# A change to a kernel

A Trainium2 kernel in Tile. Each change is traced through the code before it is run; then its result is given, and at the end why.

## The inputs

From the reference program:

~~~python
D_MODEL = 2048
BATCH = 1
SEQ = 512
DEPTH = 1
D_MIX = D_MODEL
NSA_WIDTH = D_MIX // 2
NSA_HEAD_DIM = 64
NSA_HEADS = NSA_WIDTH // NSA_HEAD_DIM
NSA_KV_HEADS = 4
NSA_GROUP = NSA_HEADS // NSA_KV_HEADS
NSA_KV_WIDTH = NSA_KV_HEADS * NSA_HEAD_DIM
CMP_BLOCK = 32
CMP_STRIDE = 16
CMP_HIDDEN = 4 * NSA_HEAD_DIM
SEL_BLOCK = 64
SEL_TOP = 8
SEL_BONUS = 1.0e4
WINDOW = 512
Q_BLOCK = 128
HGRN_WIDTH = D_MIX - NSA_WIDTH
HGRN_HEAD_DIM = 128
HGRN_HEADS = HGRN_WIDTH // HGRN_HEAD_DIM
HGRN_CHUNK = 64
EPS = 1e-6
NEG_INF = -1e30
IN_SPLITS = [NSA_WIDTH] + [NSA_KV_WIDTH] * 6 + [3 * NSA_HEADS, NSA_WIDTH] + [HGRN_WIDTH] * 4
D_IN = sum(IN_SPLITS)
kernel_name = "hymba_nsa_hgrn2_layer"
_drawn_inputs = setup_inputs
def setup_inputs(seed: int = 0) -> dict:
    key = jax.random.key(seed)
    ks = jax.random.split(key, 16)
    nrm = lambda k, shape, s: jax.random.normal(k, shape, dtype=jnp.float32) * s
    gain = lambda k, shape: 1.0 + nrm(k, shape, 0.02)
    return {
        "x": nrm(ks[0], (BATCH, SEQ, D_MODEL), 1.0),
        "norm_in": gain(ks[1], (DEPTH, D_MODEL)),
        "w_in": nrm(ks[2], (DEPTH, D_MODEL, D_IN), D_MODEL ** -0.5),
        "cmp_pe_k": nrm(ks[3], (DEPTH, CMP_BLOCK, NSA_HEAD_DIM), 0.1),
        "cmp_w1_k": nrm(ks[4], (DEPTH, CMP_BLOCK * NSA_HEAD_DIM, CMP_HIDDEN), (CMP_BLOCK * NSA_HEAD_DIM) ** -0.5),
        "cmp_w2_k": nrm(ks[5], (DEPTH, CMP_HIDDEN, NSA_HEAD_DIM), CMP_HIDDEN ** -0.5),
        "cmp_pe_v": nrm(ks[6], (DEPTH, CMP_BLOCK, NSA_HEAD_DIM), 0.1),
        "cmp_w1_v": nrm(ks[7], (DEPTH, CMP_BLOCK * NSA_HEAD_DIM, CMP_HIDDEN), (CMP_BLOCK * NSA_HEAD_DIM) ** -0.5),
        "cmp_w2_v": nrm(ks[8], (DEPTH, CMP_HIDDEN, NSA_HEAD_DIM), CMP_HIDDEN ** -0.5),
        "lower_bounds": nrm(ks[9], (DEPTH + 1, HGRN_WIDTH), 0.1),
        "nsa_out_norm": gain(ks[10], (DEPTH, NSA_WIDTH)),
        "hgrn_out_norm": gain(ks[11], (DEPTH, HGRN_WIDTH)),
        "w_out": nrm(ks[12], (DEPTH, D_MIX, D_MODEL), D_MIX ** -0.5),
        "final_norm": gain(ks[13], (D_MODEL,)),
    }
def setup_inputs(seed=0):
    import zlib
    import numpy as np
    out = dict(_drawn_inputs(seed))
    spreads = {}
    factors = {'norm_in': 2.769,
     'cmp_pe_k': 8.0,
     'nsa_out_norm': 32.608,
     'hgrn_out_norm': 31.459,
     'final_norm': 7.692,
     'cmp_pe_v': 4.57}
    for name, (base, spread) in spreads.items():
        noise = np.random.default_rng([zlib.crc32(name.encode()), seed]).standard_normal(out[name].shape)
        drawn = base * np.exp(spread * noise) if base else spread * noise
        out[name] = __import__('jax').numpy.asarray(drawn.astype(out[name].dtype))
    for name, factor in factors.items():
        out[name] = (out[name] * factor).astype(out[name].dtype)
    return out
~~~

## The kernel

This version passes the check below. Parts that the changes do not touch are left out, as marked.

~~~python
from contextlib import ExitStack
import numpy as np
import concourse.bass as bass
import concourse.tile as tile
from concourse import mybir
from concourse._compat import with_exitstack
from concourse.masks import make_identity
FP32 = mybir.dt.float32
F32R = mybir.dt.float32r
I32 = mybir.dt.int32
AF = mybir.ActivationFunctionType
ALU = mybir.AluOpType
AX = mybir.AxisListType
P = 128
S = 512
D = 2048
NT = S // P
NK = D // P
HEADS = 16
GROUPS = 4
DH = 64
HH = 8
EPS = 1e-6
BIG = 1e30
WCOLS = 1024
WBUF = 10
NSLAB = 38
PJ = 4
AHEAD = 2
FILL = (62, 62.5, 62, 41)
KWB = 4
EVA = "AD"
C_Q, C_KC, C_VC, C_KS, C_VS, C_KW, C_VW, C_GT, C_ZA = 0, 1024, 1280, 1536, 1792, 2048, 2304, 2560, 2608
C_QH, C_FH, C_IH, C_ZH = 3632, 4656, 5680, 6704
@with_exitstack
def hymba_layer(ctx: ExitStack, tc: tile.TileContext, x, norm_in, w_in, pe_k, w1_k, w2_k,
                pe_v, w1_v, w2_v, lower_bounds, nsa_norm, hgrn_norm, w_out, final_norm, out):
    nc = tc.nc
    x2 = x.rearrange("b t d -> (b t) d")
    out2 = out.rearrange("b t d -> (b t) d")
    w_in2 = w_in.rearrange("l d c -> (l d) c")
    w_out2 = w_out.rearrange("l d c -> (l d) c")
    const = ctx.enter_context(tc.tile_pool(name="const", bufs=1))
    big = ctx.enter_context(tc.tile_pool(name="big", bufs=1))
    slab = ctx.enter_context(tc.tile_pool(name="slab", bufs=NSLAB))
    small = ctx.enter_context(tc.tile_pool(name="small", bufs=2))
    psum = ctx.enter_context(tc.tile_pool(name="psum", bufs=1, space=bass.MemoryType.PSUM))
    cnt = [0, 0]
    def nm(s):
        cnt[0] += 1
        return f"{s}_{cnt[0]}"
    def sl(dt=FP32):
        return slab.tile([P, 512], dt, name=nm("s"), tag="s")
    def b8(tag, dt=FP32):
        return big.tile([P, 2048], dt, name=nm(tag), tag=tag, bufs=1)
    def b4(tag, bufs, dt=FP32):
        return big.tile([P, WCOLS], dt, name=nm(tag), tag=tag, bufs=bufs)
    def pj():
        return psum.tile([P, 512], FP32, name=nm("pj"), tag="pj", bufs=PJ)
    def ps_lp():
        return psum.tile([P, 512], FP32, name=nm("lp"), tag="lp", bufs=2)
    def ps_tp():
        return psum.tile([P, 512], FP32, name=nm("tp"), tag="tp", bufs=1)
    def ps_ot():
        return psum.tile([P, 512], FP32, name=nm("ot"), tag="ot", bufs=1)
    def sm(n, tag, dt=FP32, bufs=2):
        return small.tile([P, n], dt, name=nm(tag), tag=tag, bufs=bufs)
    def run(*gens):
        st = [[g, t, 0.0] for g, t in gens]
        while st:
            e = min(st, key=lambda e: e[2] / e[1])
            try:
                c = next(e[0])
                e[2] = max([o[2] / o[1] for o in st if o is not e]) * e[1] + 1e-6 if c is None else e[2] + c
            except StopIteration:
                st.remove(e)
    def chain(*gens):
        for g in gens:
            yield from g
    def upto(gen, cost):
        while cost > 0:
            c = next(gen, None)
            if c is None:
                return
            cost -= c
            yield c
    ident = const.tile([P, P], FP32, name="ident")
    make_identity(nc, ident)
    def rsqrt(ss, n, inv, tag, bufs=2):
        a = sm(n, tag + "a", bufs=bufs)
        nc.vector.tensor_scalar(a, ss, inv, EPS, ALU.mult, ALU.add)
        yi = sm(n, tag + "i", I32, bufs=bufs)
        nc.vector.tensor_scalar(yi, a.bitcast(I32), 1, None, ALU.logical_shift_right)
        nc.vector.tensor_scalar(yi, yi, -1, 0x5F3759DF, ALU.mult, ALU.add)
        y = yi.bitcast(FP32)
        t = sm(n, tag + "t", bufs=bufs)
        for _ in range(3):
            nc.vector.tensor_tensor(t, y, y, ALU.mult)
            nc.vector.tensor_tensor(t, t, a, ALU.mult)
            nc.vector.tensor_scalar(t, t, -0.5, 1.5, ALU.mult, ALU.add)
            nc.vector.tensor_tensor(y, y, t, ALU.mult)
        return y
    warm = const.tile([1, 1], FP32, name="warm")
    nc.vector.memset(warm, 0.0)
    nc.scalar.activation(warm, warm, AF.Exp)
    rows_g = const.tile([16, P], FP32, name="rows_g")
    nc.sync.dma_start(out=rows_g, in_=norm_in.rearrange("l (k d) -> (l k) d", d=P))
    def load_raw(src, k0, kt, c0, c, eng=None):
        raw = b4("w", WBUF)[:, 0:kt * c].rearrange("p (k c) -> p k c", k=kt)
        (eng or nc.sync).dma_start(out=raw, in_=src[k0 * P:(k0 + kt) * P, c0:c0 + c].rearrange("(k p) c -> p k c", p=P))
        return raw
    FIRST = ((0, 2), (2, 2), (4, 4), (8, 4), (12, 4))
    xt, first_w = [], []
# ... lines 114 to 124 left out
    rows = const.tile([64, P], FP32, name="rows")
    for r0, src in ((0, lower_bounds.rearrange("l (h d) -> (l h) d", d=P)),
                    (16, pe_k.rearrange("l (u i) d -> (l u) (i d)", i=2)),
                    (32, pe_v.rearrange("l (u i) d -> (l u) (i d)", i=2)),
                    (48, nsa_norm.rearrange("l (h d) -> (l h) d", d=P)),
                    (56, hgrn_norm.rearrange("l (h d) -> (l h) d", d=P))):
# ... lines 131 to 133 left out
    col = const.tile([P, 80], FP32, name="col")
# ... lines 135 to 140 left out
    def split(src_ps, g, hi, lo):
        nc.scalar.mul(hi, src_ps, g)
        nc.vector.scalar_tensor_tensor(lo, src_ps, g, hi.bitcast(FP32), ALU.mult, ALU.subtract)
    def x_turn(c):
        k0, kt = FIRST[c]
        for k in range(kt):
            kk = k0 + k
            tps = (ps_lp, ps_tp, pj, ps_lp, ps_ot, pj)[kk % 6]()
            for t in range(NT):
                nc.tensor.transpose(tps[:, t * P:(t + 1) * P], xt[c][t][:, k * P:(k + 1) * P], ident)
            split(tps, col[:, kk:kk + 1], hT[0][kk], hT[1][kk])
    ss_in = const.tile([P, NT, 5], FP32, name="ss_in")
    def x_squares(c):
        n = FIRST[c][1] * P
        for t in range(NT):
            junk = sl()
            nc.scalar.activation(junk[:, 0:n], xt[c][t], AF.Square, accum_out=ss_in[:, t, c:c + 1])
    rs = const.tile([P, 2, NT], FP32, name="rs")
    rs_bc = const.tile([P, 512], FP32, name="rs_bc")
    def x_norm():
        ss = sm(NT, "ss")
        nc.vector.tensor_reduce(ss, ss_in, AX.X, ALU.add)
        nc.vector.tensor_copy(rs[:, 0, :], rsqrt(ss, NT, 1.0 / D, "rx"))
        nc.vector.tensor_scalar(rs[:, 1, :], rs[:, 0, :], 0.5, None, ALU.mult)
        bp = ps_tp()
        for t in range(NT):
            nc.tensor.transpose(bp[:, t * P:(t + 1) * P], rs[:, 0, t:t + 1].broadcast_to([P, P]), ident)
        nc.scalar.copy(rs_bc, bp)
    lbt = const.tile([P, 4, 8], FP32, name="lbt")
# ... lines 170 to 185 left out
    dist = const.tile([P, 512], FP32, name="dist")
    nc.gpsimd.iota(dist, pattern=[[-1, 512]], base=384, channel_multiplier=1,
                   allow_small_or_imprecise_dtypes=True)
    mbias = const.tile([P, 512], FP32, name="mbias")
# ... lines 190 to 192 left out
    distc = const.tile([P, NT, 32], FP32, name="distc")
    nc.gpsimd.iota(distc, pattern=[[P, NT], [-16, 32]], base=-31, channel_multiplier=1,
                   allow_small_or_imprecise_dtypes=True)
    maskc = const.tile([P, NT, 32], FP32, name="maskc")
# ... lines 197 to 199 left out
    keepc = const.tile([P, NT, 32], FP32, name="keepc")
# ... lines 201 to 204 left out
    hmask = const.tile([P, 8, 128], I32, name="hmask")
    for m in hmf:
        nc.gpsimd.memset(m, 1.0)
    def window(v, h, step, lo, width):
        nc.gpsimd.affine_select(out=v, in_=v, pattern=[[0, 2], [-step, P // step], [0, h]], compare_op=ALU.is_ge,
                                fill=0.0, base=-lo, channel_multiplier=1)
        nc.gpsimd.affine_select(out=v, in_=v, pattern=[[0, 2], [step, P // step], [0, h]], compare_op=ALU.is_ge,
                                fill=0.0, base=lo + width - 1, channel_multiplier=-1)
# ... lines 213 to 216 left out
    for i in range(2):
        nc.gpsimd.tensor_copy(hmask[:, 4 * i:4 * i + 4, :].rearrange("p a b -> p (a b)"), hmf[i])
    def load_w(src, k0, kt, c0, c, wt=None, raw=None):
        if raw is None:
            raw = load_raw(src, k0, kt, c0, c)
        if wt is None:
            wt = (b4("w", WBUF, F32R), b4("w", WBUF, F32R))
        hi, lo = [w[:, 0:kt * c].rearrange("p (k c) -> p k c", k=kt) for w in wt]
        nc.scalar.copy(hi, raw)
        nc.vector.tensor_tensor(lo, raw, hi.bitcast(FP32), ALU.subtract)
        return hi, lo
# ... lines 228 to 230 left out
        def prepare(c):
            w = load_w(w_in2, FIRST[c][0], FIRST[c][1], C_KC, 256, raw=first_w[c])
            x_turn(c)
            return w
# ... lines 235 to 249 left out
    def proj_fm(acc, c0, c):
# ... lines 251 to 254 left out
        for k0 in range(0, NK, kt):
            hi, lo = load_w(w_in2, k0, kt, c0, c)
            for j in range(n):
                for k in range(kt):
# ... lines 259 to 264 left out
                    if k % 4 == 3 or k == kt - 1:
                        yield mm * (k % 4 + 1)
    def proj_tm(acc, src, aT, c0, c, done=None):
        kt = WCOLS // c
        acc += [pj() for _ in range(NT)]
        mm = 0.215 * 3 * c / 512
        groups = [[(k0, min(kt, NK - k0))] for k0 in range(0, NK, kt)]
        if len(groups) > 2:
            groups[-2:] = [groups[-2] + groups[-1]]
        for gr in groups:
            end = sum(gr[-1])
            while end > len(aT[0]):
                yield None
            ws = [load_w(src, k0, n, c0, c) for k0, n in gr]
            for t in range(NT):
                o = acc[t][:, 0:c]
                for (k0, n), (hi, lo) in zip(gr, ws):
                    for k in range(n):
                        kk = k0 + k
                        ah, al = aT[0][kk][:, t * P:(t + 1) * P], aT[1][kk][:, t * P:(t + 1) * P]
                        nc.tensor.matmul(o, ah, hi[:, k, :], start=kk == 0, stop=False)
                        nc.tensor.matmul(o, al, hi[:, k, :], start=False, stop=False)
                        nc.tensor.matmul(o, ah, lo[:, k, :], start=False, stop=kk == NK - 1)
                if done is not None and end == NK:
                    done(t, acc[t])
                yield mm * (end - gr[0][0])
    kc_hi = const.tile([P, P], F32R, name="kc_hi")
    kc_lo = const.tile([P, P], F32R, name="kc_lo")
# ... lines 293 to 317 left out
    def compress(blk, w1, w2, is_k):
        w1h = []
        for u0 in range(0, 16, 4):
            w = b4("w", WBUF).rearrange("p (u c) -> p u c", u=4)
            nc.sync.dma_start(out=w, in_=w1[0, u0 * P:(u0 + 4) * P, :].rearrange("(u p) c -> p u c", p=P))
            w1h.append(w)
            if u0 == 0:
                w2t = sl()[:, 0:256].rearrange("p (f a d) -> p f a d", f=2, a=2)
                for a in range(2 if is_k else 1):
                    nc.sync.dma_start(out=w2t[:, :, a, :], in_=w2[0].rearrange("(f p) d -> p f d", p=P))
                h1p = [ps_lp(), ps_lp()]
            for u in range(u0, u0 + 4):
                for hf in range(2):
                    nc.tensor.matmul(h1p[hf][:, 0:P], w[:, u % 4, hf * P:(hf + 1) * P],
                                     blk[u // 4][:, (u % 4) * P:(u % 4 + 1) * P], start=u == 0, stop=u == 15)
            yield 1.7
        h1 = sl()
        a, b = h1[:, 0:256], h1[:, 256:512]
        for hf in range(2):
            nc.scalar.copy(a[:, hf * P:(hf + 1) * P], h1p[hf][:, 0:P])
        nc.vector.tensor_tensor(b, a, a, ALU.mult)
        nc.vector.tensor_scalar(b, b, 0.044715, 1.0, ALU.mult, ALU.add)
        nc.vector.tensor_tensor(b, b, a, ALU.mult)
        nc.scalar.activation(b, b, AF.Tanh, scale=float(np.sqrt(2.0 / np.pi)))
        nc.vector.scalar_tensor_tensor(b, b, 1.0, a, ALU.add, ALU.mult)
        yield 1.0
        cp = ps_tp()
        if is_k:
            for hf in range(2):
                nc.tensor.matmul(cp[:, 0:P], w2t[:, hf].rearrange("p a d -> p (a d)"), b[:, hf * P:(hf + 1) * P],
                                 start=hf == 0, stop=hf == 1)
            nc.scalar.mul(kc_hi, cp[:, 0:P], 0.5)
            nc.vector.scalar_tensor_tensor(kc_lo, cp[:, 0:P], 0.5, kc_hi.bitcast(FP32), ALU.mult, ALU.subtract)
        else:
            br = [sl(), sl()]
            for hf in range(2):
                nc.scalar.copy(br[hf].rearrange("p (g r n) -> p g r n", g=4, r=4),
                               b[:, hf * P:(hf + 1) * P].rearrange("p (g n) -> p g n", g=4).unsqueeze(2)
                               .broadcast_to([P, 4, 4, 32]))
            yield 0.5
            for g in range(4):
                for hf in range(2):
                    nc.tensor.matmul(cp[:, g * DH:(g + 1) * DH], br[hf][:, g * P:(g + 1) * P], w2t[:, hf, 0, :],
                                     start=hf == 0, stop=hf == 1)
            for r in range(4):
                pr = slice(r * 32, (r + 1) * 32)
                for i in range(2):
                    dst = vc_bd[i].rearrange("p (g c) -> p g c", g=2)[pr, :, r * DH:(r + 1) * DH]
                    src = cp[pr, i * P:(i + 1) * P].rearrange("p (g d) -> p g d", g=2)
                    if i:
                        nc.vector.tensor_scalar(dst, src, 0.5, None, ALU.mult)
                    else:
                        nc.scalar.mul(dst, src, 0.5)
        yield 0.5
    def split_dma(acc_ps, scale, dsts):
        f, hi, lo = sl(), sl(F32R), sl(F32R)
        nc.vector.scalar_tensor_tensor(f, acc_ps, scale, rs_bc, ALU.mult, ALU.mult)
        nc.scalar.copy(hi, f)
        nc.vector.tensor_tensor(lo, f, hi.bitcast(FP32), ALU.subtract)
        for dst, half_, part, half in dsts:
            src = (hi, lo)[part]
            nc.sync.dma_start(out=dst[half_ * 64:half_ * 64 + 64, :].bitcast(FP32),
                              in_=src[half * 64:half * 64 + 64, :].bitcast(FP32))
    kd = [[None, None] for _ in range(GROUPS)]
    q2 = [None] * HEADS
    def make_kd(g2, b):
        acc = []
        yield from proj_fm(acc, (C_KS, C_KW)[b] + g2 * P, P)
        if b == 0:
            t = [sl(F32R) for _ in range(4)]
            v = t
        else:
            t = [small.tile([P, 544], F32R, name=nm("kw"), tag="kw", bufs=KWB) for _ in range(4)]
            v = [a[:, 32:544] for a in t]
            for i in range(4):
                g = 2 * g2 + i // 2
                src = (kc_hi, kc_lo)[i % 2]
                nc.gpsimd.tensor_copy(t[i][:, 0:32], src[:, g * 32:(g + 1) * 32].bitcast(FP32))
        split_dma(acc[0], 1.0, [(v[0], 0, 0, 0), (v[0], 1, 0, 0), (v[1], 0, 1, 0), (v[1], 1, 1, 0),
                                (v[2], 0, 0, 1), (v[2], 1, 0, 1), (v[3], 0, 1, 1), (v[3], 1, 1, 1)])
        kd[2 * g2][b], kd[2 * g2 + 1][b] = t[0:2], t[2:4]
    def make_q(p):
        acc = []
        yield from proj_fm(acc, C_Q + p * P, P)
        qe, qo = sl(F32R), sl(F32R)
        split_dma(acc[0], -DH ** -0.5, [(qe, 0, 0, 0), (qe, 1, 1, 0), (qo, 0, 0, 1), (qo, 1, 1, 1)])
        q2[2 * p], q2[2 * p + 1] = qe, qo
    v_tok = [sl() for _ in range(NT)]
    gates = const.tile([P, NT, 48], FP32, name="gates")
    def vs_done(t, acc):
        nc.scalar.mul(v_tok[t][:, 0:256], acc[:, 0:256], rs[:, 0, t:t + 1])
    def vw_done(t, acc):
        nc.scalar.mul(v_tok[t][:, 256:512], acc[:, 0:256], rs[:, 0, t:t + 1])
        nc.scalar.activation(gates[:, t, :], acc[:, 256:304], AF.Tanh, scale=rs[:, 1, t:t + 1])
        nc.vector.tensor_scalar(gates[:, t, :], gates[:, t, :], 0.5, 0.5, ALU.mult, ALU.add)
    o_nsa = [None] * 8
    ycs = {}
    def slope(h):
        return float(np.float32(2.0 ** (-8.0 * (h + 1) / 16)))
    def head_setup(h):
        g, r = h // 4, h % 4
        if h % 2 == 0:
            o_nsa[h // 2] = sl()
        if r == 0:
            ycs[g] = sl()
        yv = ycs[g].rearrange("p (i r n) -> p i r n", i=4, r=4)[:, :, r, :]
        nc.gpsimd.tensor_scalar(yv, distc, slope(h), None, ALU.mult)
        nc.gpsimd.tensor_tensor(yv, yv, maskc, ALU.add)
        bias = sl()
        nc.vector.scalar_tensor_tensor(bias, dist, slope(h), mbias, ALU.mult, ALU.add)
        return {"h": h, "yv": yv, "bias": bias, "ls": sm(8, "ls", bufs=3), "pt": [[None] * 3 for _ in range(2)]}
    def scores(e, i, b):
        h, yv = e["h"], e["yv"]
        n = (i + 1) * P
        qs = q2[h][:, i * P:(i + 1) * P]
        kh, kl = kd[h // 4][b]
        lp = ps_lp()
        w = 32 if b == 1 and i < 3 else 0
        f = 0 if b == 0 or i < 3 else 32
        nc.tensor.matmul(lp[:, 0:n + w], qs, kh[:, f:f + n + w], start=True, stop=False)
        nc.tensor.matmul(lp[:, 0:n + w], qs, kl[:, f:f + n + w], start=False, stop=True)
        if b == 1 and i == 0:
            q3 = q2[h][:, 3 * P:4 * P]
            nc.tensor.matmul(lp[:, 160:192], q3, kh[:, 0:32], start=True, stop=False)
            nc.tensor.matmul(lp[:, 160:192], q3, kl[:, 0:32], start=False, stop=True)
        y = sl()
        mn = sm(1, "mn", bufs=6)
        nc.vector.tensor_tensor_reduce(out=y[:, 0:n], in0=e["bias"][:, 384 - i * P:512], in1=lp[:, w:w + n],
                                       scale=1.0, scalar=3e38, op0=ALU.add, op1=ALU.min, accum_out=mn)
        if b == 1 and i == 0:
            nc.vector.tensor_tensor(yv[:, 0:4:3, :], yv[:, 0:4:3, :],
                                    lp[:, 0:320].rearrange("p (a c) -> p a c", a=2)[:, :, 0:32], ALU.add)
        elif w:
            nc.vector.tensor_tensor(yv[:, i, :], yv[:, i, :], lp[:, 0:32], ALU.add)
        nc.scalar.activation(y[:, 0:n], y[:, 0:n], AF.Exp, bias=mn, scale=-1.0,
                             accum_out=e["ls"][:, 2 * i + b:2 * i + b + 1])
        return y
    def flip(e, i, b, y):
        n = (i + 1) * P
        pt = e["pt"]
        tps = pj()
        for j in range(i + 1):
            nc.tensor.transpose(tps[:, j * P:(j + 1) * P], y[:, j * P:(j + 1) * P], ident)
        if i % 2 == 0:
            for c in range(1 + i // 2):
                pt[b][i // 2 + c] = sl()
        pa_, pb_, pc_ = pt[b]
        if i == 0:
            parts = [(pa_[:, 0:P], tps[:, 0:P])]
        elif i == 1:
            parts = [(pa_[:, P:3 * P], tps[:, 0:2 * P])]
        else:
            q0 = (i - 2) * P
            parts = [(pb_.rearrange("p (j c) -> p j c", j=2)[:, :, q0:q0 + P],
                      tps[:, 0:2 * P].rearrange("p (j c) -> p j c", j=2)),
                     (pc_[:, q0:q0 + (i - 1) * P], tps[:, 2 * P:n])]
        for dst, src in parts:
            cnt[1] += 1
            if EVA[cnt[1] % len(EVA)] == "A":
                nc.scalar.copy(dst, src)
            else:
                nc.vector.tensor_copy(dst, src)
    def weigh(e, i):
        g = e["h"] // 4
        if i == 1:
            e["ot"] = ps_ot()
            steps = [(0, 0, 0, 2), (1, 0, 2, 1)]
        else:
            steps = [(0, 1, 0, 2), (1, 1, 2, 2), (2, 2, 0, 2), (3, 2, 2, 1)]
        for j, pi, o0, w in steps:
            q0 = (i + 1 - w) * P
            for b in range(2):
                nc.tensor.matmul(e["ot"][b * 64:(b + 1) * 64, q0:(i + 1) * P],
                                 v_tok[j][:, b * 256 + g * DH:b * 256 + (g + 1) * DH],
                                 e["pt"][b][pi][:, o0 * P:(o0 + w) * P], start=j == 0, stop=j == i,
                                 skip_group_check=True)
    def head_out(e):
        h, ls = e["h"], e["ls"]
        ots = sl()
        nc.scalar.copy(ots, e["ot"])
        nc.vector.reciprocal(ls, ls)
        lsv = ls.rearrange("p (i b) -> p i b", b=2)
        nc.vector.tensor_tensor(lsv, lsv, gates[:, :, 3 * h + 1:3 * h + 3], ALU.mult)
        yield 0.1
        otk = ps_tp()
        for i in range(NT):
            nc.tensor.transpose(otk[:, i * P:(i + 1) * P], ots[:, i * P:(i + 1) * P], ident)
        tmp = sl()
        nc.vector.tensor_tensor(tmp.rearrange("p (a d) -> p a d", d=DH), otk.rearrange("p (a d) -> p a d", d=DH),
                                ls.unsqueeze(2).broadcast_to([P, 8, DH]), ALU.mult)
        t4 = tmp.rearrange("p (i b d) -> p i b d", i=4, b=2)
        oc = o_nsa[h // 2].rearrange("p (i r d) -> p i r d", i=4, r=2)[:, :, h % 2, :]
        nc.gpsimd.tensor_tensor(oc, t4[:, :, 0, :], t4[:, :, 1, :], ALU.add)
        yield 0.5
    def attention():
        units = [(h, i, b) for h in range(HEADS) for i in range(NT) for b in range(2)]
        es, ys_, late = {}, {}, []
        def step(gen):
            return next(gen, None)
        for u in range(len(units) + AHEAD):
            if u < len(units):
                h, i, b = units[u]
                while q2[h] is None or kd[h // 4][b] is None:
                    yield None
                if h not in es:
                    es[h] = head_setup(h)
                ys_[u] = scores(es[h], i, b)
                yield (0.24, 0.24, 0.33, 0.44)[i]
            v = u - AHEAD
            if v >= 0:
                h, i, b = units[v]
                flip(es[h], i, b, ys_.pop(v))
                yield 0.11 * (i + 1)
                if late:
                    c = next(late[0], None)
                    if c is None:
                        late.pop(0)
                    else:
                        yield c
                if b == 1 and i % 2 == 1:
                    if i == 3:
                        weigh(es[h], 1)
                        weigh(es[h], 3)
                        yield 2.5
                        late.append(head_out(es.pop(h)))
                        if h % 4 == 3:
                            late.append(attn_cmp(h // 4))
        for g in late:
            yield from g
    def attn_cmp(g):
        yc = ycs[g]
        yv = yc.rearrange("p (i r n) -> p i r n", i=4, r=4)
        y3 = yc.rearrange("p (a n) -> p a n", n=32)
        mn = sm(16, "cmn")
        nc.vector.tensor_reduce(mn, y3, AX.X, ALU.min)
        nc.vector.tensor_tensor(y3, y3, mn.unsqueeze(2).broadcast_to([P, 16, 32]), ALU.subtract)
        nc.scalar.activation(yc, yc, AF.Exp, scale=-1.0)
        nc.vector.tensor_tensor(yv, yv, keepc.unsqueeze(2).broadcast_to([P, 4, 4, 32]), ALU.mult)
        lsum = sm(16, "cls")
        nc.vector.tensor_reduce(lsum, y3, AX.X, ALU.add)
        nc.vector.tensor_scalar(lsum, lsum, 1e-30, None, ALU.max)
        nc.vector.reciprocal(lsum, lsum)
        gc = gates[:, :, 12 * g:12 * g + 12].rearrange("p i (r b) -> p i r b", b=3)
        l4 = lsum.rearrange("p (i r) -> p i r", i=4)
        nc.vector.tensor_tensor(l4, l4, gc[:, :, :, 0], ALU.mult)
        nc.vector.tensor_tensor(y3, y3, lsum.unsqueeze(2).broadcast_to([P, 16, 32]), ALU.mult)
        yield 0.5
        tps = ps_tp()
        for i in range(NT):
            nc.tensor.transpose(tps[:, i * P:(i + 1) * P], yc[:, i * P:(i + 1) * P], ident)
        pct = sl()
        nc.scalar.copy(pct, tps)
        yield 0.5
        vb = vc_bd[g // 2][:, (g % 2) * 256:(g % 2 + 1) * 256]
        for i0 in range(0, NT, 2):
            ocp = ps_tp()
            for i in range(2):
                nc.tensor.matmul(ocp[:, i * 256:(i + 1) * 256], pct[:, (i0 + i) * P:(i0 + i + 1) * P], vb,
                                 start=True, stop=True)
            for pr in range(2):
                oc = o_nsa[2 * g + pr].rearrange("p (i c) -> p i c", i=4)[:, i0:i0 + 2, :]
                nc.vector.tensor_tensor(oc, oc, ocp.rearrange("p (i c) -> p i c", i=2)[:, :, pr * P:(pr + 1) * P],
                                        ALU.add)
            yield 0.9
    o_h = [None] * HH
    def hgrn_head(hh, x0, f, vt):
# ... lines 584 to 593 left out
        def tot():
            nb = 512 // lv["h"]
            return lv["t"][:, lv["off"]:lv["off"] + nb].rearrange("p (b two) -> p b two", two=2)
        def halves(a, h, side):
            return a.rearrange("p (b two h) -> p b two h", two=2, h=h)[:, :, side, :]
        def right2(a, jp, h):
            return a[:, jp * 256:(jp + 1) * 256].rearrange("p (j b two h) -> p j b two h",
                                                           j=2, two=2, h=h)[:, :, :, 1, :]
        def bc(col_, h):
            return col_.unsqueeze(2).broadcast_to([P, 256 // h, h])
        def up_q():
            h = lv["h"]
            v = halves(qp, h, 1)
            nc.vector.tensor_tensor(v, v, bc(tot()[:, :, 0], h), ALU.mult)
        def up_k():
            h = lv["h"]
            v = halves(k, h, 0)
            nc.vector.tensor_tensor(v, v, bc(tot()[:, :, 1], h), ALU.mult)
        def up_t():
            h = lv["h"]
            tv = tot()
            nb = 512 // h
            off = 0 if h == 1 else lv["off"] + nb
            nc.vector.tensor_tensor(tt[:, off:off + nb // 2], tv[:, :, 0], tv[:, :, 1], ALU.mult)
            lv.update(t=tt, off=off, h=2 * h)
# ... lines 619 to 639 left out
        for mi, h in ((1, 2), (4, 8)):
# ... lines 641 to 649 left out
            for jp in range(2):
                nc.scalar.copy(x[jp][:, :, 64:128].rearrange("p j (b h) -> p j b h", h=2 * h), right2(qp, jp, 2 * h))
                nc.vector.tensor_tensor(
                    x[jp][:, :, 128:192].rearrange("p j (b h) -> p j b h", h=2 * h), right2(qp, jp, 2 * h),
# ... lines 654 to 657 left out
            yield 1.3
        while lv["h"] < 32:
            up_q()
            up_k()
            up_t()
        lp = ps_tp()
        for j in range(NT):
            for s in range(2):
                b0 = j * P + s * 64
                nc.tensor.matmul(lp[s * 64:s * 64 + 32, j * 32:(j + 1) * 32], k[:, b0:b0 + 32], qp[:, b0 + 32:b0 + 64],
                                 start=True, stop=True)
        d5 = dg.rearrange("p (j a w) -> p j a w", j=4, w=32)
        for s in range(2):
            nc.scalar.copy(d5[s * 64:s * 64 + 32, :, 2 * s + 1, :],
                           lp[s * 64:s * 64 + 32, 0:P].rearrange("p (j w) -> p j w", j=4))
        up_q()
        up_k()
        up_t()
        lp = ps_tp()
        for j in range(NT):
            nc.tensor.matmul(lp[0:64, j * 64:(j + 1) * 64], k[:, j * P:j * P + 64], qp[:, j * P + 64:j * P + 128],
                             start=True, stop=True)
        nc.vector.tensor_copy(dg.rearrange("p (j t) -> p j t", j=4)[0:64, :, 64:128],
                              lp[0:64, 0:256].rearrange("p (j w) -> p j w", j=4))
        up_q()
        up_k()
        up_t()
        yield 1.2
        off = lv["off"]
        tps = ps_tp()
        for j in range(3):
            nc.tensor.transpose(tps[:, j * P:(j + 1) * P], k[:, j * P:(j + 1) * P], ident)
        kt = sl()
        nc.scalar.copy(kt[:, 0:384], tps[:, 0:384])
        yield 0.6
        def v(j):
            return vt[j][:, (hh % 4) * P:(hh % 4 + 1) * P]
        sp = ps_lp()
        for j in range(3):
            nc.tensor.matmul(sp[:, j * P:(j + 1) * P], kt[:, j * P:(j + 1) * P], v(j), start=True, stop=True)
        st = sl()
        nc.scalar.copy(st[:, 0:P], sp[:, 0:P])
        for j in (1, 2):
            nc.vector.scalar_tensor_tensor(st[:, j * P:(j + 1) * P], st[:, (j - 1) * P:j * P], tt[:, off + j:off + j + 1],
                                           sp[:, j * P:(j + 1) * P], ALU.mult, ALU.add)
        yield 0.7
        op = ps_ot()
        for i in range(NT):
            ob = op[:, i * P:(i + 1) * P]
            nc.tensor.matmul(ob, dg[:, i * P:(i + 1) * P], v(i), start=True, stop=i == 0)
            if i:
                nc.tensor.matmul(ob, qp[:, i * P:(i + 1) * P], st[:, (i - 1) * P:i * P], start=False, stop=True)
        o = sl()
        nc.scalar.copy(o, op)
        o_h[hh] = o
        yield 1.5
    hq, hf_, hv = {}, {}, {}
    def hgrn_v(c):
        hv[c] = [sl() for _ in range(NT)]
        def done(t, acc):
            nc.scalar.mul(hv[c][t], acc, rs[:, 0, t:t + 1])
        yield from proj_tm([], w_in2, hT, C_IH + c * 512, 512, done)
    def hgrn_qf(c):
        hq[c], hf_[c] = [], []
        acc = []
        yield from proj_fm(acc, C_QH + c * 256, 256)
        for a in range(2):
            x0 = [sl()[:, 0:384].rearrange("p (j c) -> p j c", j=2) for _ in range(2)]
            for jp in range(2):
                cs = slice(jp * 256, (jp + 1) * 256)
                nc.vector.tensor_tensor(x0[jp][:, :, 0:P], acc[a][:, cs].rearrange("p (j t) -> p j t", j=2),
                                        rs_bc[:, cs].rearrange("p (j t) -> p j t", j=2), ALU.mult)
            hq[c].append(x0)
        acc = []
        yield from proj_fm(acc, C_FH + c * 256, 256)
        for a in range(2):
            f = sl()
            nc.vector.tensor_tensor(f, acc[a], rs_bc, ALU.mult)
            nc.scalar.activation(f, f, AF.Tanh, scale=0.5)
            hf_[c].append(f)
    mT = [[], []]
    def gate_chunk(zc, o_list, nh, sz):
        nh4 = 4 * nh
        d = P // nh
        ss = sm(4 * nh4, "oss")
        for a, o in enumerate(o_list):
            sq = sl()
# ... lines 745 to 752 left out
        if zc < 2:
            m = [[sl(F32R) for _ in range(4)] for _ in range(2)]
        else:
            m = [[t[:, k * 512:(k + 1) * 512] for k in range(4)]
                 for t in (b8(f"hh{zc - 2}", F32R), b8(f"hl{zc - 2}", F32R))]
        def flip_m(a):
            tps = ps_tp()
            for i in range(NT):
                nc.tensor.transpose(tps[:, i * P:(i + 1) * P], o_list[a][:, i * P:(i + 1) * P], ident)
            c = 64 + 4 * zc + a
            split(tps, col[:, c:c + 1], m[0][a], m[1][a])
            mT[0].append(m[0][a])
            mT[1].append(m[1][a])
        for a, o in enumerate(o_list):
            for i in range(NT):
# ... lines 768 to 776 left out
    def z_proj(c0, sz):
        def done(t, acc):
            th = sl()
            nc.scalar.activation(th, acc, AF.Tanh, scale=rs[:, 1, t:t + 1])
            nc.vector.scalar_tensor_tensor(th, th, 1.0, acc, ALU.add, ALU.mult)
            sz.append(th)
        yield from proj_tm([], w_in2, hT, c0, 512, done)
    KC, VC = [], []
    with tc.manual_schedule(engines={mybir.EngineType.PE, mybir.EngineType.Activation, mybir.EngineType.DVE}):
        first_proj(KC)
    consts()
    x_norm()
    kblk = blocks(KC, 32)
    run((proj_fm(VC, C_VC, 256), 1))
    run((proj_tm([], w_in2, hT, C_VS, 256, vs_done), 21), (compress(kblk, w1_k, w2_k, True), 10))
    vblk = blocks(VC, 48)
    run((chain(proj_tm([], w_in2, hT, C_VW, 304, vw_done), make_kd(0, 0), make_kd(0, 1), make_q(0)), 56),
        (compress(vblk, w1_v, w2_v, False), 20))
    fill = [make_q(1), make_q(2), make_kd(1, 0), make_q(3), make_kd(1, 1)] + [make_q(p) for p in range(4, 8)]
    run((attention(), 160), (chain(*fill, hgrn_qf(0)), 135))
    run((hgrn_v(0), 41))
    sz = [[] for _ in range(4)]
    fill = chain(hgrn_qf(1), hgrn_v(1), hgrn_qf(2), hgrn_qf(3), z_proj(C_ZA, sz[0]), z_proj(C_ZA + 512, sz[1]))
    for c, t in enumerate(FILL):
        run((chain(*[hgrn_head(2 * c + a, hq[c][a], hf_[c][a], hv[c // 2]) for a in range(2)]), 17),
            (upto(fill, t), t))
    run((fill, 41), (gate_chunk(0, o_nsa[0:4], 2, sz[0]), 10.5))
    run((z_proj(C_ZH, sz[2]), 41), (gate_chunk(1, o_nsa[4:8], 2, sz[1]), 10.5))
    run((z_proj(C_ZH + 512, sz[3]), 41), (gate_chunk(2, o_h[0:4], 1, sz[2]), 10.5))
    ys = [[None] * 4 for _ in range(NT)]
    yss = const.tile([P, NT, 5], FP32, name="yss")
    fns = []
    def out_done(c):
        def done(t, acc):
            y = sl()
            nc.sync.dma_start(out=y, in_=x2[t * P:(t + 1) * P, c * 512:(c + 1) * 512])
            nc.vector.tensor_tensor(y, y, acc, ALU.add)
            junk = sl()
            nc.scalar.activation(junk, y, AF.Square, accum_out=yss[:, t, c:c + 1])
            nc.gpsimd.tensor_tensor(y, y, fns[c], ALU.mult)
            ys[t][c] = y
        return done
    def last_weights(lo, hi):
        for i in range(lo, hi):
            if i < 4:
                if i % 2 == 0:
                    pair = b8(f"hh{2 + i // 2}", F32R), b8(f"hl{2 + i // 2}", F32R)
                wt = [a[:, (i % 2) * 1024:(i % 2 + 1) * 1024] for a in pair]
            else:
                wt = None
            last_w.append(load_w(w_out2, 2 * i, 2, 1536, 512, wt))
            yield 1.0
    def last_chunk():
        for t in range(NT):
            y, junk = sl(), sl()
            nc.sync.dma_start(out=y, in_=x2[t * P:(t + 1) * P, 1536:2048])
            ys[t][3] = y
            a, pre = sm(3, "la"), sm(1, "lp")
            for h, cs in enumerate((slice(0, 256), slice(256, 512)) if t == NT - 1 else (slice(0, 512),)):
                acc = pj()
                for k in range(NK):
                    ah, al = mT[0][k][:, t * P:(t + 1) * P], mT[1][k][:, t * P:(t + 1) * P]
                    hi, lo = [w[:, k % 2, cs] for w in last_w[k // 2]]
                    nc.tensor.matmul(acc[:, cs], ah, hi, start=k == 0, stop=False)
                    nc.tensor.matmul(acc[:, cs], al, hi, start=False, stop=False)
                    nc.tensor.matmul(acc[:, cs], ah, lo, start=False, stop=k == NK - 1)
                nc.vector.tensor_tensor(y[:, cs], y[:, cs], acc[:, cs], ALU.add)
                nc.scalar.activation(junk[:, cs], y[:, cs], AF.Square, accum_out=yss[:, t, 3 + h:4 + h])
                last = 3 + h
            nc.vector.tensor_reduce(pre, yss[:, t, 0:last], AX.X, ALU.add)
            nc.vector.tensor_scalar(pre, pre, 1.0 / D, EPS, ALU.mult, ALU.add)
            v, g, u = [a[:, i:i + 1] for i in range(3)]
            nc.vector.tensor_scalar(v, yss[:, t, last:last + 1], 1.0 / D, pre, ALU.mult, ALU.add)
            nc.vector.tensor_scalar(g.bitcast(I32), v.bitcast(I32), 1, None, ALU.logical_shift_right)
            nc.vector.tensor_scalar(g.bitcast(I32), g.bitcast(I32), -1, 0x5F3759DF, ALU.mult, ALU.add)
            nc.vector.tensor_scalar(v, v, -0.5, None, ALU.mult)
            for _ in range(3):
                nc.vector.scalar_tensor_tensor(u, g, g, v, ALU.mult, ALU.mult)
                nc.vector.scalar_tensor_tensor(g, u, 1.5, g, ALU.add, ALU.mult)
            for c in (1, 0, 2, 3):
                y = ys[t][c]
                if c == 3:
                    nc.vector.scalar_tensor_tensor(y, y, g, fns[3], ALU.mult, ALU.mult)
                elif c == 1:
                    nc.vector.tensor_scalar(y, y, g, None, ALU.mult)
                else:
                    nc.scalar.mul(y, y, g)
                nc.sync.dma_start(out=out2[t * P:(t + 1) * P, c * 512:(c + 1) * 512], in_=y)
    last_w = []
    for c in range(3):
        f = sl()
        nc.sync.dma_start(out=f, in_=final_norm.unsqueeze(0)[:, c * 512:(c + 1) * 512].partition_broadcast(P))
        fns.append(f)
        p = proj_tm([], w_out2, mT, c * 512, 512, out_done(c))
        if c == 0:
            run((p, 41), (gate_chunk(3, o_h[4:8], 1, sz[3]), 17))
        elif c == 1:
            run((p, 1))
        else:
            f = sl()
            nc.sync.dma_start(out=f, in_=final_norm.unsqueeze(0)[:, 1536:2048].partition_broadcast(P))
            fns.append(f)
            run((p, 41), (last_weights(0, 4), 5))
            run((last_weights(4, 8), 1))
    last_chunk()
    import concourse.tile as _t
    print('FREE', _t.free_sbuf_bytes_per_partition(tc))
_INS = ["x", "norm_in", "w_in", "cmp_pe_k", "cmp_w1_k", "cmp_w2_k", "cmp_pe_v", "cmp_w1_v", "cmp_w2_v",
        "lower_bounds", "nsa_out_norm", "hgrn_out_norm", "w_out", "final_norm"]
_OUTS = [((1, S, D), "float32")]
def kernel(**inputs):
    import concourse.bacc as _bacc
    from concourse.bass_utils import run_bass_kernel_spmd as _run
    nc = _bacc.Bacc("TRN2", target_bir_lowering=False, num_devices=1)
    arrays, args = {}, []
    for name in _INS:
        a = np.ascontiguousarray(inputs[name])
        arrays[f"in_{name}_dram"] = a
        args.append(nc.dram_tensor(f"in_{name}_dram", a.shape, mybir.dt.from_np(a.dtype), kind="ExternalInput").ap())
    for i, (shape, dtype) in enumerate(_OUTS):
        dt = mybir.dt.from_np(np.dtype(dtype))
        args.append(nc.dram_tensor(f"out_{i}_dram", shape, dt, kind="ExternalOutput").ap())
    with tile.TileContext(nc) as tc:
        hymba_layer(tc, *args)
    r = _run(nc, [arrays], core_ids=[0])
    return r.results[0]["out_0_dram"]
~~~

## The check

Each version is built for the chip and then run in the instruction-level simulator with its race detector on. The run must end, and the outputs must be finite and agree with the reference within bounds. A version can fail by a data race, a semaphore race, a deadlock, NaN or inf, wrong values, a read of memory that it has not written, or a refusal by the build. The simulator fills memory that was never written with NaN and refuses most reads of bytes that still belong to an earlier tile. Tile gives a tile its slot at its first write; tiles of one tag take their slots in the order in which the code first writes them, while other ready work may be reordered; a deadlock over slots is found when the kernel is built.

## Change 1, to the kernel above

~~~diff
--- before.py
+++ after.py
@@ -24,7 +24,8 @@
 BIG = 1e30
 WCOLS = 1024
 WBUF = 10
-NSLAB = 38
+NSLAB = 25
+NLATE = 13
 PJ = 4
 AHEAD = 2
 FILL = (62, 62.5, 62, 41)
@@ -51,6 +52,9 @@
         return f"{s}_{cnt[0]}"
     def sl(dt=FP32):
         return slab.tile([P, 512], dt, name=nm("s"), tag="s")
+    space = {}
+    def late():
+        return space["late"].tile([P, 512], FP32, name=nm("l"), tag="l", bufs=NLATE)
     def b8(tag, dt=FP32):
         return big.tile([P, 2048], dt, name=nm(tag), tag=tag, bufs=1)
     def b4(tag, bufs, dt=FP32):
@@ -387,12 +391,13 @@
             t = [sl(F32R) for _ in range(4)]
             v = t
         else:
-            t = [small.tile([P, 544], F32R, name=nm("kw"), tag="kw", bufs=KWB) for _ in range(4)]
-            v = [a[:, 32:544] for a in t]
+            t = [small.tile([P, 672], F32R, name=nm("kw"), tag="kw", bufs=KWB) for _ in range(4)]
+            v = [a[:, 160:672] for a in t]
             for i in range(4):
                 g = 2 * g2 + i // 2
                 src = (kc_hi, kc_lo)[i % 2]
-                nc.gpsimd.tensor_copy(t[i][:, 0:32], src[:, g * 32:(g + 1) * 32].bitcast(FP32))
+                nc.gpsimd.tensor_copy(t[i][:, 0:P], kd[g][0][i % 2][:, 0:P].bitcast(FP32))
+                nc.gpsimd.tensor_copy(t[i][:, P:160], src[:, g * 32:(g + 1) * 32].bitcast(FP32))
         split_dma(acc[0], 1.0, [(v[0], 0, 0, 0), (v[0], 1, 0, 0), (v[1], 0, 1, 0), (v[1], 1, 1, 0),
                                 (v[2], 0, 0, 1), (v[2], 1, 0, 1), (v[3], 0, 1, 1), (v[3], 1, 1, 1)])
         kd[2 * g2][b], kd[2 * g2 + 1][b] = t[0:2], t[2:4]
@@ -425,71 +430,70 @@
         nc.gpsimd.tensor_tensor(yv, yv, maskc, ALU.add)
         bias = sl()
         nc.vector.scalar_tensor_tensor(bias, dist, slope(h), mbias, ALU.mult, ALU.add)
-        return {"h": h, "yv": yv, "bias": bias, "ls": sm(8, "ls", bufs=3), "pt": [[None] * 3 for _ in range(2)]}
+        pt = space["pt"].tile([P, 2, 1664], FP32, name=nm("pt"), tag="pt", bufs=2)
+        return {"h": h, "yv": yv, "bias": bias, "ls": sm(8, "ls", bufs=3), "pt": pt}
+    def soften(e, i, b, y, lp):
+        n = (i + 1) * P
+        mn = sm(1, "mn", bufs=6)
+        nc.vector.tensor_tensor_reduce(out=y, in0=e["bias"][:, 384 - i * P:512], in1=lp,
+                                       scale=1.0, scalar=3e38, op0=ALU.add, op1=ALU.min, accum_out=mn)
+        return mn
+    def expo(e, i, b, y, mn):
+        nc.scalar.activation(y, y, AF.Exp, bias=mn, scale=-1.0, accum_out=e["ls"][:, 2 * i + b:2 * i + b + 1])
     def scores(e, i, b):
         h, yv = e["h"], e["yv"]
         n = (i + 1) * P
         qs = q2[h][:, i * P:(i + 1) * P]
+        lp = ps_lp()
+        y = sl()
+        if b is None:
+            kh, kl = kd[h // 4][1]
+            nc.tensor.matmul(lp[:, 0:288], qs, kh[:, 0:288], start=True, stop=False)
+            nc.tensor.matmul(lp[:, 0:288], qs, kl[:, 0:288], start=False, stop=True)
+            q3 = q2[h][:, 3 * P:4 * P]
+            nc.tensor.matmul(lp[:, 288:320], q3, kh[:, P:160], start=True, stop=False)
+            nc.tensor.matmul(lp[:, 288:320], q3, kl[:, P:160], start=False, stop=True)
+            mns = [soften(e, 0, c, y[:, c * P:(c + 1) * P], lp[:, c * 160:c * 160 + P]) for c in range(2)]
+            nc.vector.tensor_tensor(yv[:, 0:4:3, :], yv[:, 0:4:3, :],
+                                    lp[:, 0:448].rearrange("p (a c) -> p a c", c=32)[:, 4:14:5, :], ALU.add)
+            for c in range(2):
+                expo(e, 0, c, y[:, c * P:(c + 1) * P], mns[c])
+            return y
         kh, kl = kd[h // 4][b]
-        lp = ps_lp()
         w = 32 if b == 1 and i < 3 else 0
-        f = 0 if b == 0 or i < 3 else 32
+        f = 0 if b == 0 else 160 - w
         nc.tensor.matmul(lp[:, 0:n + w], qs, kh[:, f:f + n + w], start=True, stop=False)
         nc.tensor.matmul(lp[:, 0:n + w], qs, kl[:, f:f + n + w], start=False, stop=True)
-        if b == 1 and i == 0:
-            q3 = q2[h][:, 3 * P:4 * P]
-            nc.tensor.matmul(lp[:, 160:192], q3, kh[:, 0:32], start=True, stop=False)
-            nc.tensor.matmul(lp[:, 160:192], q3, kl[:, 0:32], start=False, stop=True)
-        y = sl()
-        mn = sm(1, "mn", bufs=6)
-        nc.vector.tensor_tensor_reduce(out=y[:, 0:n], in0=e["bias"][:, 384 - i * P:512], in1=lp[:, w:w + n],
-                                       scale=1.0, scalar=3e38, op0=ALU.add, op1=ALU.min, accum_out=mn)
-        if b == 1 and i == 0:
-            nc.vector.tensor_tensor(yv[:, 0:4:3, :], yv[:, 0:4:3, :],
-                                    lp[:, 0:320].rearrange("p (a c) -> p a c", a=2)[:, :, 0:32], ALU.add)
-        elif w:
+        mn = soften(e, i, b, y[:, 0:n], lp[:, w:w + n])
+        if w:
             nc.vector.tensor_tensor(yv[:, i, :], yv[:, i, :], lp[:, 0:32], ALU.add)
-        nc.scalar.activation(y[:, 0:n], y[:, 0:n], AF.Exp, bias=mn, scale=-1.0,
-                             accum_out=e["ls"][:, 2 * i + b:2 * i + b + 1])
+        expo(e, i, b, y[:, 0:n], mn)
         return y
     def flip(e, i, b, y):
-        n = (i + 1) * P
         pt = e["pt"]
         tps = pj()
-        for j in range(i + 1):
+        nb = 2 if b is None else i + 1
+        for j in range(nb):
             nc.tensor.transpose(tps[:, j * P:(j + 1) * P], y[:, j * P:(j + 1) * P], ident)
-        if i % 2 == 0:
-            for c in range(1 + i // 2):
-                pt[b][i // 2 + c] = sl()
-        pa_, pb_, pc_ = pt[b]
-        if i == 0:
-            parts = [(pa_[:, 0:P], tps[:, 0:P])]
-        elif i == 1:
-            parts = [(pa_[:, P:3 * P], tps[:, 0:2 * P])]
+        src = tps[:, 0:nb * P].rearrange("p (j c) -> p j c", c=P)
+        if b is None:
+            dst = pt[:, :, 0:P]
         else:
-            q0 = (i - 2) * P
-            parts = [(pb_.rearrange("p (j c) -> p j c", j=2)[:, :, q0:q0 + P],
-                      tps[:, 0:2 * P].rearrange("p (j c) -> p j c", j=2)),
-                     (pc_[:, q0:q0 + (i - 1) * P], tps[:, 2 * P:n])]
-        for dst, src in parts:
-            cnt[1] += 1
-            if EVA[cnt[1] % len(EVA)] == "A":
-                nc.scalar.copy(dst, src)
-            else:
-                nc.vector.tensor_copy(dst, src)
-    def weigh(e, i):
+            dst = pt[:, b, 0:1536].rearrange("p (j c) -> p j c", c=384)[:, 0:nb, i * P:(i + 1) * P] if i < 3 else \
+                pt[:, b, 128:1664].rearrange("p (j c) -> p j c", c=384)[:, :, 256:384]
+        cnt[1] += 1
+        if EVA[cnt[1] % len(EVA)] == "A":
+            nc.scalar.copy(dst, src)
+        else:
+            nc.vector.tensor_copy(dst, src)
+    def weigh(e):
         g = e["h"] // 4
-        if i == 1:
-            e["ot"] = ps_ot()
-            steps = [(0, 0, 0, 2), (1, 0, 2, 1)]
-        else:
-            steps = [(0, 1, 0, 2), (1, 1, 2, 2), (2, 2, 0, 2), (3, 2, 2, 1)]
-        for j, pi, o0, w in steps:
-            q0 = (i + 1 - w) * P
+        e["ot"] = ps_ot()
+        for j in range(NT):
             for b in range(2):
-                nc.tensor.matmul(e["ot"][b * 64:(b + 1) * 64, q0:(i + 1) * P],
+                nc.tensor.matmul(e["ot"][b * 64:(b + 1) * 64, j * P:512],
                                  v_tok[j][:, b * 256 + g * DH:b * 256 + (g + 1) * DH],
-                                 e["pt"][b][pi][:, o0 * P:(o0 + w) * P], start=j == 0, stop=j == i,
+                                 e["pt"][:, b, j * 512:384 * j + 512], start=j == 0, stop=j == 3,
                                  skip_group_check=True)
     def head_out(e):
         h, ls = e["h"], e["ls"]
@@ -510,39 +514,37 @@
         nc.gpsimd.tensor_tensor(oc, t4[:, :, 0, :], t4[:, :, 1, :], ALU.add)
         yield 0.5
     def attention():
-        units = [(h, i, b) for h in range(HEADS) for i in range(NT) for b in range(2)]
-        es, ys_, late = {}, {}, []
+        units = [(h, i, b) for h in range(HEADS) for i in range(NT) for b in ((0, 1) if i else (None,))]
+        es, ys_, behind = {}, {}, []
         def step(gen):
             return next(gen, None)
         for u in range(len(units) + AHEAD):
             if u < len(units):
                 h, i, b = units[u]
-                while q2[h] is None or kd[h // 4][b] is None:
+                while q2[h] is None or kd[h // 4][1] is None:
                     yield None
                 if h not in es:
                     es[h] = head_setup(h)
                 ys_[u] = scores(es[h], i, b)
-                yield (0.24, 0.24, 0.33, 0.44)[i]
+                yield (0.4, 0.24, 0.33, 0.44)[i]
             v = u - AHEAD
             if v >= 0:
                 h, i, b = units[v]
                 flip(es[h], i, b, ys_.pop(v))
-                yield 0.11 * (i + 1)
-                if late:
-                    c = next(late[0], None)
+                yield 0.11 * max(i + 1, 2)
+                if behind:
+                    c = next(behind[0], None)
                     if c is None:
-                        late.pop(0)
+                        behind.pop(0)
                     else:
                         yield c
-                if b == 1 and i % 2 == 1:
-                    if i == 3:
-                        weigh(es[h], 1)
-                        weigh(es[h], 3)
-                        yield 2.5
-                        late.append(head_out(es.pop(h)))
-                        if h % 4 == 3:
-                            late.append(attn_cmp(h // 4))
-        for g in late:
+                if b == 1 and i == 3:
+                    weigh(es[h])
+                    yield 2.5
+                    behind.append(head_out(es.pop(h)))
+                    if h % 4 == 3:
+                        behind.append(attn_cmp(h // 4))
+        for g in behind:
             yield from g
     def attn_cmp(g):
         yc = ycs[g]
@@ -707,13 +709,13 @@
             nc.tensor.matmul(ob, dg[:, i * P:(i + 1) * P], v(i), start=True, stop=i == 0)
             if i:
                 nc.tensor.matmul(ob, qp[:, i * P:(i + 1) * P], st[:, (i - 1) * P:i * P], start=False, stop=True)
-        o = sl()
+        o = late()
         nc.scalar.copy(o, op)
         o_h[hh] = o
         yield 1.5
     hq, hf_, hv = {}, {}, {}
     def hgrn_v(c):
-        hv[c] = [sl() for _ in range(NT)]
+        hv[c] = [late() for _ in range(NT)]
         def done(t, acc):
             nc.scalar.mul(hv[c][t], acc, rs[:, 0, t:t + 1])
         yield from proj_tm([], w_in2, hT, C_IH + c * 512, 512, done)
@@ -793,7 +795,9 @@
     run((chain(proj_tm([], w_in2, hT, C_VW, 304, vw_done), make_kd(0, 0), make_kd(0, 1), make_q(0)), 56),
         (compress(vblk, w1_v, w2_v, False), 20))
     fill = [make_q(1), make_q(2), make_kd(1, 0), make_q(3), make_kd(1, 1)] + [make_q(p) for p in range(4, 8)]
-    run((attention(), 160), (chain(*fill, hgrn_qf(0)), 135))
+    with tc.tile_pool(name="pt", bufs=2) as space["pt"]:
+        run((attention(), 160), (chain(*fill, hgrn_qf(0)), 135))
+    space["late"] = ctx.enter_context(tc.tile_pool(name="late", bufs=NLATE))
     run((hgrn_v(0), 41))
     sz = [[] for _ in range(4)]
     fill = chain(hgrn_qf(1), hgrn_v(1), hgrn_qf(2), hgrn_qf(3), z_proj(C_ZA, sz[0]), z_proj(C_ZA + 512, sz[1]))
@@ -808,7 +812,7 @@
     fns = []
     def out_done(c):
         def done(t, acc):
-            y = sl()
+            y = late()
             nc.sync.dma_start(out=y, in_=x2[t * P:(t + 1) * P, c * 512:(c + 1) * 512])
             nc.vector.tensor_tensor(y, y, acc, ALU.add)
             junk = sl()
@@ -879,8 +883,6 @@
             run((p, 41), (last_weights(0, 4), 5))
             run((last_weights(4, 8), 1))
     last_chunk()
-    import concourse.tile as _t
-    print('FREE', _t.free_sbuf_bytes_per_partition(tc))
 _INS = ["x", "norm_in", "w_in", "cmp_pe_k", "cmp_w1_k", "cmp_w2_k", "cmp_pe_v", "cmp_w1_v", "cmp_w2_v",
         "lower_bounds", "nsa_out_norm", "hgrn_out_norm", "w_out", "final_norm"]
 _OUTS = [((1, S, D), "float32")]
~~~

### Trace

**1. Hunks, in order.**
- `NSLAB` 38→25, `NLATE = 13`; `late()` on tag "l" of a pool opened later.
- `make_kd`: kw tiles go from 544 to 672 columns, with a new Pool copy from `kd[g][0]`.
- `head_setup`: one `pt` tile `[P, 2, 1664]`, tag "pt", two slots.
- `soften`/`expo` are factored out; `scores` gains a `b is None` unit with lp columns 0:320.
- `flip` does one strided copy; `weigh` does one pass over ot, columns `j*P:512`.
- `attention` has 7 units per head, the list is renamed `behind`, and only `kd[..][1]` is waited on.
- `o`, `hv` and the out `y` move to "l"; pool "pt" closes before "late" opens; a print is removed.

**2. kw tile contents.** Columns 0:128 come from `kd[g][0][i % 2][:, 0:P]`, 128:160 from kc, and 160:672 from the DMAs through `v`. Is `kd[g][0]` set when read? With g2=0, g is 0,0,1,1. `make_kd(0, 0)` stands before `make_kd(0, 1)` in one chain, and `make_kd(1, 0)` before `make_kd(1, 1)` in `fill`. Index 0 is hi and 1 is lo in both lists, as `split_dma` fills v[0] with part 0 and v[1] with part 1. The copy is SBUF to SBUF on Pool, which is legal. Waiting only on `kd[h // 4][1]` suffices, since [0] is assigned earlier.

**3. Merged unit, i=0.** `kh[:, 0:288]` gives lp 0:128 selected scores, 128:160 compressed, 160:288 window. The q3 group then writes 288:320 with `start=True`. Does that start destroy 0:288? The PSUM page of the Trainium skill says the flag clears bits and not data; the first group has already stopped, and nothing accumulates there again. `soften` reads c*160 : c*160+128, so 0:128 and 160:288. The `yv` add views 448 columns as 14 blocks of 32 and takes `4:14:5`, blocks 4 and 9, columns 128:160 and 288:320, into yv 0 and 3. Only written columns are touched. `ls` columns 0 and 1 are filled by `expo`.

**4. Other units.** i=1, b=1: w=32, f=128, `kh[:, 128:416]`, so 32 compressed columns and then 256 of kw. i=2 reaches 128+416=544. i=3: w=0, f=160, end 672, exactly the tile width. b=0: f=0, ending at n≤512 in a 512-wide tile. `lp[:, w:w + n]` ends at most at 512. These indices are exact.

**5. pt layout.** Block (key j, query i) belongs at 384j+128i.
- None unit: `pt[:, :, 0:P]` is (0,0) for both b.
- i=1: 128 and 512. i=2: 256, 640, 1024.
- i=3: base 128 + 384j + 256 = 384j+384, so 384, 768, 1152, 1536.

`weigh` reads 512j to 384j+512: [0,512), [512,896), [1024,1280), [1536,1664). Are all of these written? j=0: 0,128,256,384. j=1: 512,640,768. j=2: 1024,1152. j=3: 1536. The gaps 896:1024 and 1280:1536 are never read. Every flip of the head precedes `weigh`, which sits behind `b == 1 and i == 3`, the last unit.

**6. ot accumulation.** j=0 starts all 512 columns; j=1..3 add on 128:, 256:, 384:. b=0 writes partitions 0–63 and b=1 writes 64–127. Does the second start clear the first's bits? The PSUM page puts the zero region at bank × written quadrants, so the two halves are independent. N=512 fits one bank and the moving limit of the TensorE page. Columns that get no explicit stop are under `skip_group_check=True`, and the reader comes after all eight matmuls.

**7. pt slots.** Head h+2 first writes in its None flip, after `weigh` of h in code; two slots serve. No release needs a later pt.

**8. Slab at 25 during attention.** The danger is a cycle in which live tiles can be released only after further allocations. y tiles free through flips, which need no slab, so they are not hard holders.
- Around `make_kd(1, 0)`: v_tok 4, kd 2, new kd 4 with hi/lo 2, q 2, o_nsa 3, ycs 2, bias 1, `vc_bd` 2 = 22.
- Around `make_q(3)`: v_tok 4, kd 8, o_nsa 3, ycs 1, bias 1, q 2, hi/lo/qe/qo 4 = 23 (`vc_bd` not counted).
- `make_kd(1, 1)` waits for kw slots of heads 0–7 while holding hi and lo: 4+8+4+1+1+2+2 = 22 (`vc_bd` not counted), leaving slots for the remaining y.
- `make_q(7)` near head 12: 4+4+7+1+1+2+4 = 23 (`vc_bd` not counted).
- Head 15 with the four x0 of `hgrn_qf(0)`: 4+4+8+1+1+2+4 = 24, one left for y, ots or tmp, each freed in turn.

Tight, but no cycle is found. The interleaving cost inside proj_fm is not printed, so the meeting points are approximate.

**9. Late pool.** hv[0] 4 + hv[1] 4 + o_h[0..3] = 12; then hv[1] 4 + o_h 8 = 12. Output: the first `done` runs only after `len(aT[0])` reaches 16, when all of o_h has been flipped; then y is 3·4 = 12. All are within 13. Is the pool open before its first use? `hgrn_v(0)` is run after `space["late"]` is set, and the only hgrn work inside attention, `hgrn_qf(0)`, uses `sl`.

**10. Slab after attention.** gate_chunk(1): mT 8, growing m to 8, o_nsa 4 shrinking, sz[1] 4, sz[2] up to 4. If m tiles replace o tiles one chunk at a time, about 24. gate_chunk(2): mT 16 + sz[2] 4 + sz[3] 4 + one sq = 25, exactly the bound if sq is the sole temporary. Last chunk: mT 16 + fns 4 + y + junk = 22, with short overlaps. The hgrn_head and gate_chunk temporaries are partly left out; no overflow is shown in what is printed. The passing 38 minus 12 late tiles gives 26, so 25 is not proved from it.

**11. Space.** 13·2048 = 26624 bytes leave slab; pt takes 2·2·1664·4 = 26624 and late 13·2048 = 26624, opened after pt closes, so the two do not add. kw grows 4·512 = 2048 bytes in all. The complete total cannot be formed, because some lines are left out. Reuse of pt's bytes by late goes through Tile's pool release, which supplies the waits.

**12. Weighing.** The arithmetic of layouts, slices and slots closes everywhere printed. The riskiest new access is `e["pt"][:, b, j * 512:384 * j + 512]`, closed by the flip destination `c=384` blocks. The residual risks are a slab deadlock in the gate phase and the 2 KiB of growth; neither is shown by a line. The forecast is a pass.

Verdict before the run: it passes the check (chance of passing: 77 in 100).

### Result

The version passed the check. It also gave the right result on a Trainium2 chip.

## Why change 1 passed

A near version deadlocked:

~~~text
DeadlockException: Deadlock detected!
Tile s_1592_8668 (needed by I-8669, InstActivation from kernel.py::819) is waiting for a slot of tag 's' of pool 'slab' (bufs=25); all of that tag's slots are held by s_1392_7249, s_1393_7250, s_1394_7251, s_1395_7252, s_1396_7253, s_1397_7254, s_1398_7255, s_1399_7256, s_1425_7452, s_1426_7453, s_1427_7454, s_1428_7455, s_1429_7456, s_1430_7457, s_1431_7458, s_1432_7459, s_1548_8341, s_1550_8359, s_1552_8377, s_1554_8395, s_1556_8401, s_1585_8611, s_1587_8629, s_1589_8647, s_1591_8665.
[cut]
~~~

From that version to this one:

~~~diff
--- before.py
+++ after.py
@@ -813,5 +813,5 @@
     def out_done(c):
         def done(t, acc):
-            y = sl()
+            y = late()
             nc.sync.dma_start(out=y, in_=x2[t * P:(t + 1) * P, c * 512:(c + 1) * 512])
             nc.vector.tensor_tensor(y, y, acc, ALU.add)
@@ -884,6 +884,4 @@
             run((last_weights(4, 8), 1))
     last_chunk()
-    import concourse.tile as _t
-    print('FREE', _t.free_sbuf_bytes_per_partition(tc))
 _INS = ["x", "norm_in", "w_in", "cmp_pe_k", "cmp_w1_k", "cmp_w2_k", "cmp_pe_v", "cmp_w1_v", "cmp_w2_v",
         "lower_bounds", "nsa_out_norm", "hgrn_out_norm", "w_out", "final_norm"]
~~~

The place most likely to break was the slot count of tag `s` in the output phase. Each `y` made by `out_done` is stored in `ys[t][c]` and read again only in `last_chunk`, because `g` needs all four column chunks, so none is freed during the chunk loop.

The near version kept `y = sl()`. Its message shows 25 holders. By their numbering, likely 8 + 8 are the `m` tiles of gate chunks 0 and 1 (`if zc < 2`), four are chunk 0's `y`, one is `fns[1]`, and four are chunk 1's `y`. That is 16 + 4 + 1 + 4 = 25. The waiting tile, needed by an `InstActivation`, is then likely the last `junk` of chunk 1. The `m` tiles, the `y` tiles and `fns[1]` all have later readers, and here these stand behind the waiting tile, so nothing frees a slot.

`y = late()` moves twelve long-lived tiles to tag `l`, which has 13 slots. Slab then holds 16 plus `fns[1]` plus a `junk`, about 18. `done` runs only at `end == NK`, after `end > len(aT[0])` has held the generator until all sixteen `mT` entries exist, so the `o_h` tiles are past their last reader. The first kernel kept `y` in slab safely with `NSLAB = 38`. The rule, that a tile waits until a slot's holder is released, comes from the message.

The trace in hindsight. The forecast was right. Step 9 decided it: twelve `y` tiles against 13 slots, after `o_h` is done. It never counted those tiles in slab, the place the near version broke.

Step 10, "fns 4": `fns[c]` is read only in chunk c, so one is live in the last chunk; 16 + 1 + 2 = 19, not 22.

Step 8 keeps dead tiles: `kd[g][0]` is two tiles per group. `make_q(3)` and `make_kd(1, 1)` at heads 4 to 7 have kd 6, not 8; `make_q(7)` at head 12 has 2, not 4. At head 15, "24, one left" is 4 + 2 + 8 + 1 + 1 + 1 + 4 = 21, or 22 with `vc_bd[1]`; the two `f` tiles, which it also omits, make 24 if they are live by then.

Gate-phase sums in step 10 rested on left-out lines. The build settles slots and space.

To carry over. When a pool is cut and its long-lived tiles are moved to another tag, follow each tile to its last reader and count live tiles per tag at the latest phase, including those kept in lists such as `ys` until the end.
